# A change to a kernel

A Trainium2 kernel in Tile. Each change is traced through the code before it is run; then its result is given, and at the end why.

## The inputs

From the reference program:

~~~python
D_MODEL = 2048
BATCH = 1
SEQ = 256
DEPTH = 1
HEAD_DIM = 64
N_Q_HEADS = 16
N_KV_HEADS = 2
GQA_GROUP = N_Q_HEADS // N_KV_HEADS
ATTN_WIDTH = N_Q_HEADS * HEAD_DIM
KV_WIDTH = N_KV_HEADS * HEAD_DIM
WINDOW = 128
BLOCK = 128
MIX_WIDTH = D_MODEL
CONV_WIDTH = MIX_WIDTH - ATTN_WIDTH
CONV_GROUP_SIZE = 64
N_CONV_GROUPS = CONV_WIDTH // CONV_GROUP_SIZE
CONV_KERNEL = 31
IN_WIDTH = ATTN_WIDTH + 2 * KV_WIDTH + 2 * CONV_WIDTH
D_FF = 5632
LN_EPS = 1e-5
DEEPNORM_ALPHA = (2.0 * DEPTH) ** 0.25
DEEPNORM_BETA = (8.0 * DEPTH) ** -0.25
ATTN_SCALE = 1.0 / math.sqrt(HEAD_DIM)
kernel_name = "hymba_swa_sink_conformer_conv_macaron_deepnorm"
_drawn_inputs = setup_inputs
def setup_inputs(seed: int = 0) -> dict:
    key = jax.random.key(seed)
    ks = jax.random.split(key, 24)
    L = DEPTH
    nrm = lambda k, shape, s: jax.random.normal(k, shape, jnp.float32) * s
    gain = lambda k, n: 1.0 + nrm(k, (L, n), 0.02)
    return {
        "x": nrm(ks[0], (BATCH, SEQ, D_MODEL), 1.0),
        "ffn1_w_gate": nrm(ks[1], (L, D_MODEL, D_FF), D_MODEL ** -0.5),
        "ffn1_w_up": nrm(ks[2], (L, D_MODEL, D_FF), D_MODEL ** -0.5),
        "ffn1_w_down": nrm(ks[3], (L, D_FF, D_MODEL), D_FF ** -0.5 * DEEPNORM_BETA),
        "ln1_g": gain(ks[4], D_MODEL),
        "ln1_b": nrm(ks[5], (L, D_MODEL), 0.02),
        "w_in": nrm(ks[6], (L, D_MODEL, IN_WIDTH), D_MODEL ** -0.5),
        "b_in": nrm(ks[7], (L, IN_WIDTH), 0.02),
        "attn_sinks": nrm(ks[8], (L, N_Q_HEADS), 0.5),
        "conv_dw_w": nrm(ks[9], (L, CONV_KERNEL, CONV_WIDTH), CONV_KERNEL ** -0.5),
        "conv_dw_b": nrm(ks[10], (L, CONV_WIDTH), 0.02),
        "conv_ln_g": gain(ks[11], CONV_WIDTH),
        "conv_ln_b": nrm(ks[12], (L, CONV_WIDTH), 0.02),
        "w_out": nrm(ks[13], (L, MIX_WIDTH, D_MODEL), MIX_WIDTH ** -0.5 * DEEPNORM_BETA),
        "b_out": nrm(ks[14], (L, D_MODEL), 0.02),
        "ln2_g": gain(ks[15], D_MODEL),
        "ln2_b": nrm(ks[16], (L, D_MODEL), 0.02),
        "ffn2_w_gate": nrm(ks[17], (L, D_MODEL, D_FF), D_MODEL ** -0.5),
        "ffn2_w_up": nrm(ks[18], (L, D_MODEL, D_FF), D_MODEL ** -0.5),
        "ffn2_w_down": nrm(ks[19], (L, D_FF, D_MODEL), D_FF ** -0.5 * DEEPNORM_BETA),
        "ln3_g": gain(ks[20], D_MODEL),
        "ln3_b": nrm(ks[21], (L, D_MODEL), 0.02),
    }
def setup_inputs(seed=0):
    import zlib
    import numpy as np
    out = dict(_drawn_inputs(seed))
    spreads = {}
    factors = {'ln1_g': 2.81,
     'b_in': 6.866,
     'attn_sinks': 48.72,
     'conv_dw_b': 6.252,
     'conv_ln_g': 102.507,
     'conv_ln_b': 102.192,
     'b_out': 29.601,
     'ln2_g': 2.712,
     'ln2_b': 2.874,
     'ln3_g': 23.669,
     'ln3_b': 22.844,
     'ln1_b': 5.714}
    for name, (base, spread) in spreads.items():
        noise = np.random.default_rng([zlib.crc32(name.encode()), seed]).standard_normal(out[name].shape)
        drawn = base * np.exp(spread * noise) if base else spread * noise
        out[name] = __import__('jax').numpy.asarray(drawn.astype(out[name].dtype))
    for name, factor in factors.items():
        out[name] = (out[name] * factor).astype(out[name].dtype)
    return out
~~~

## The kernel

This version passes the check below. Parts that the changes do not touch are left out, as marked.

~~~python
import math
from contextlib import ExitStack
import concourse.bass as bass
import concourse.tile as tile
from concourse import mybir
from concourse._compat import with_exitstack
from concourse.masks import make_identity
F32 = mybir.dt.float32
F32R = mybir.dt.float32r
BF16 = mybir.dt.bfloat16
I32 = mybir.dt.int32
AF = mybir.ActivationFunctionType
ALU = mybir.AluOpType
AX = mybir.AxisListType
PSUM = bass.MemoryType.PSUM
P = 128
D = 2048
S = 256
DFF = 5632
KT = D // P
JT = DFF // P
JA = 24
JG = 2
NC_ = D // 512
HD = 64
NT = 8
CK = 31
ALPHA = 2.0 ** 0.25
SCALE = 1.0 / math.sqrt(HD)
EPS = 1e-5
NEG = -1e30
RSQRT_SEED = float(0x5F3759DF)
RAW_BUFS = 4
RING = 8
LEAD = 7
SKEW = 6
BEHIND = 7
LAST = 8
BC = 6
ORDER = "ccqqccqqccqqcc"
CAP = 1.6
FILL = 4.0
CONV_AT = (1, 3, 1)
HB = 5
TURNS = 4
WARM = 15
POOL_FIRST = (2, 3)
POOL_SPLITS = range(8, 76)
ZB = 5
LN_AT = (
# ... lines 51 to 53 left out
ATT = ((1, 1, 3, 3, 6, 8, 9), (1, 2, 4, 4, 6, 8, 9))
ENGINES = {getattr(mybir.EngineType, e) for e in ("PE", "DVE", "Activation", "Pool", "SP")}
class Steps:
    def __init__(self, nc, pool, sources, head, pooled, xT, x_raw, xcat):
        self.nc, self.pool, self.sources, self.head, self.pooled = nc, pool, sources, head, pooled
        self.xT, self.x_raw, self.xcat = xT, x_raw, xcat
        self.loaded = self.open = self.whole = self.done = self.used = self.now = 0
        self.jobs, self.ready = [], {}
        self.later, self.background, self.backlog = [], None, 0.0
        self.most = len(sources)
        n = KT // 2
        self.order = [g * n + t for t in range(TURNS) for g in range(2)]
        self.order += [g * n + t for g in range(2) for t in range(TURNS, n)]
    def get_x(self, k0, nk):
        k = slice(k0, k0 + nk)
        src = self.xT[k0 // 2].rearrange("p (k n) -> p k n", k=2)
        self.nc.sync.dma_start(self.x_raw[:, k], src)
        self.jobs.append((None, self.x_raw[:, k], self.xcat[:, k]))
    def get(self, raw, n, at, width):
        src = self.sources[n][:, at : at + width] if n >= 4 else self.head[n, at // 512]
        self.nc.sync.dma_start(raw[:, at : at + width], src)
        self.jobs.append((n, raw[:, at : at + width], at))
    def raw(self):
        n = self.loaded
        self.loaded += 1
        self.open += 1
        return self.pool.tile([P, 1024], F32, tag="raw", name=f"raw{n}", bufs=RAW_BUFS)
    def load(self):
        while self.open < RAW_BUFS and self.loaded < len(self.sources):
            n = self.loaded
            if n < 4:
                raws = [self.raw(), self.raw()]
                self.get_x(n, 2)
                for q in range(2):
                    for i in range(2):
                        self.get(raws[i], n + i, q * 512, 512)
                self.jobs += [("free", None, None)] * 2
                continue
            raw = self.raw()
            if n < len(self.order) and self.order[n] < KT // 2:
                self.get_x(2 * self.order[n], 2)
            self.get(raw, n, 0, 1024)
            self.jobs.append(("free", None, None))
    def split(self):
        nc = self.nc
        n, raw, at = self.jobs.pop(0)
        if n is None:
            nc.scalar.copy(at[:, :, 0, :], raw)
            nc.vector.tensor_tensor(out=at[:, :, 1, :], in0=raw, in1=at[:, :, 0, :].bitcast(F32), op=ALU.subtract)
        else:
            if n not in self.ready:
                self.ready[n] = [
                    self.pool.tile([P, 1024], F32R, tag=t, name=f"{t}{n}", bufs=RING) for t in ("hi", "lo")
                ]
            cols = slice(at, at + raw.shape[1])
            hi, lo = (t[:, cols] for t in self.ready[n])
            nc.scalar.copy(hi, raw)
            eng = nc.gpsimd if n in self.pooled else nc.vector
            eng.tensor_tensor(out=lo, in0=raw, in1=hi.bitcast(F32), op=ALU.subtract)
            if eng is nc.vector:
                self.vector(1.16, 1.3)
            if cols.stop == 1024:
                self.whole = n + 1
        while self.jobs and self.jobs[0][0] == "free":
            self.jobs.pop(0)
            self.open -= 1
            self.load()
    def ahead(self, most):
        while most > 0 and self.jobs:
            n = self.jobs[0][0]
            if n is not None and n >= min(self.used + LEAD, self.done + RING, self.most):
                break
            self.split()
            most -= 1
    def take(self):
        n = self.used
        self.used += 1
        while n >= self.whole:
            self.split()
        return self.ready.pop(n)
    def release(self):
        self.done += 1
    def until(self, n=None):
        self.most = len(self.sources) if n is None else self.used + n
    def at(self, delay, work, after=False):
        self.later.append((self.now + delay, after, work))
    def vector(self, us, ready=0.0):
        self.backlog = max(self.backlog, ready) + us
    def tensor(self, us):
        self.backlog = max(0.0, self.backlog - us)
    def tick(self, us):
        self.tensor(us)
        if self.background is not None:
            self.background()
    def step(self, us=2.6):
        self.now += 1
        self.tensor(us)
        for after in (False, True):
            due = [x for x in self.later if x[0] <= self.now and x[1] == after]
            self.later = [x for x in self.later if not (x[0] <= self.now and x[1] == after)]
            for x in due:
                x[2]()
            if not after:
                self.ahead(2)
        if self.background is not None:
            self.background()
@with_exitstack
# ... lines 161 to 163 left out
):
    nc = tc.nc
    const = ctx.enter_context(tc.tile_pool(name="const", bufs=1))
    small = ctx.enter_context(tc.tile_pool(name="small", bufs=4))
    wpool = ctx.enter_context(tc.tile_pool(name="wpool", bufs=1))
    act = ctx.enter_context(tc.tile_pool(name="act", bufs=1))
    psA = ctx.enter_context(tc.tile_pool(name="psA", bufs=2, space=PSUM))
    psB, psC = (ctx.enter_context(tc.tile_pool(name=n, bufs=2, space=PSUM)) for n in ("psB", "psC"))
    xcat = act.tile([P, KT, 2, S], F32R, tag="xcat", name="xcat0")
    sources = []
    def add_ffn(wu, wd):
        for j0, j1 in ((0, JA), (JA, JT)):
            for g in range(j0 // JG, j1 // JG):
                sources.extend(wu[g, q, h] for q in range(4) for h in range(2))
            for c in range(NC_):
                sources.extend(wd[c, g, h] for g in range(j0 // 4, j1 // 4) for h in range(2))
    add_ffn(wu1, wd1)
    first = len(sources)
    sources.extend(win[i, h] for i in range(26) for h in range(2))
    for half in (0, 1):
        for c in range(NC_):
            sources.extend(wout[c, 2 * half + g, h] for g in range(2) for h in range(2))
    second = len(sources)
    add_ffn(wu2, wd2)
    pooled = {first + i for i in POOL_SPLITS}
    for n in (first, second):
        pooled |= {n + i for i in POOL_FIRST}
    pooled.add(second + BEHIND - 1)
    xt = act.tile([P, 2, D], F32, tag="xt", name="xt")
    st = Steps(nc, wpool, sources, head, pooled, xT, xt.rearrange("p b (k n) -> p (b k) n", n=S), xcat)
    st.load()
    ones = act.tile([P, 1024], BF16, tag="z", name="ones", bufs=ZB)
    nc.vector.memset(ones[:, :256], 1.0)
    idle = psA.tile([P, 2, 512], F32, tag="gu", name="idle")
    for _ in range(WARM):
        nc.tensor.matmul(idle[:, 0, :256], ones[:, :P], ones[:, :256], start=True, stop=True)
    ident = const.tile([P, P], F32, name="ident")
    make_identity(nc, ident)
    mask = const.tile([P, 3 * P], BF16, name="mask")
    nc.gpsimd.memset(mask, 0.0)
    for lo_, base, mult, step in ((0, 0, 1, -1), (P, -1, -1, 1), (2 * P, 0, 1, -1)):
# ... lines 205 to 208 left out
    bias = const.tile([P, 26], F32, name="bias")
    cw_sb = const.tile([P, NT, CK], F32, name="cw_sb")
    cp_sb = const.tile([P, 3, NT], F32, name="cp_sb")
    psink = const.tile([P, NT, 2, 2], F32, name="psink")
    nsink = const.tile([P, NT, 2, 2], F32, name="nsink")
    def load_constants():
        nc.sync.dma_start(bias, b_in)
        nc.sync.dma_start(cw_sb, cw)
        nc.sync.dma_start(cp_sb, cpar)
        nc.sync.dma_start(
            psink, sinks.rearrange("t b h -> (t b h)").partition_broadcast(P).rearrange("p (t b h) -> p t b h", t=NT, b=2)
        )
        nc.gpsimd.tensor_scalar(out=nsink, in0=psink, scalar1=-1.0, scalar2=None, op0=ALU.mult)
        nc.gpsimd.tensor_scalar(out=bias[:, 18:], in0=bias[:, 18:], scalar1=0.5, scalar2=None, op0=ALU.mult)
        nc.gpsimd.tensor_scalar(out=cw_sb, in0=cw_sb, scalar1=0.5, scalar2=None, op0=ALU.mult)
    def load_tokens(b):
        nc.sync.dma_start(xt[:, b], x[b * P : (b + 1) * P, :])
        st.at(4, lambda: nc.scalar.mul(xt[:, b], xt[:, b], ALPHA))
    def row_chunk(r, c, name):
        t = act.tile([P, 512], F32, tag="bc", name=name, bufs=BC)
        nc.sync.dma_start(t, rows[r, c * 512 : (c + 1) * 512].partition_broadcast(P))
        return t
    waiting = []
    def settle():
        if waiting:
            waiting.pop(0)()
    def evacuate(ps, b, c, factor, stats, stay=False, at=0):
        width = ps.shape[1]
        x_ = xt[:, b, c * 512 + at : c * 512 + at + width]
        y = ps if stay else x_
        nc.vector.scalar_tensor_tensor(out=y, in0=ps, scalar=factor, in1=x_, op0=ALU.mult, op1=ALU.add)
        st.vector(0.66, 0.3)
        if stats is not None:
            settle()
            w = 512 * NC_ // stats[b].shape[1]
            for g in range(0, width, w):
                nc.vector.bn_stats(out=stats[b][:, (512 * c + at + g) // w, :], in_=y[:, g : g + w])
    def new_stats(name, parts=1):
        tiles = [small.tile([P, NC_ * (1 + b), 6], F32, tag=f"st{b}", name=f"{name}{b}", bufs=1) for b in range(2)]
        return [t[:, : NC_ * (parts if b else 1)] for b, t in enumerate(tiles)]
    def rsqrt(var, y, between=()):
        v = small.tile([P, 1], F32, tag="rs_v", name="rs_v")
        w = small.tile([P, 1], F32, tag="rs_w", name="rs_w")
        t = small.tile([P, 1], F32, tag="rs_t", name="rs_t")
# ... lines 253 to 263 left out
    def norm_to_features(b, stats, par, gcol, xc):
# ... lines 265 to 267 left out
        def turn(c):
            if c % 2 == 0:
                tps.append(psA.tile([P, 2, 4, P], F32, tag="gu", name=f"tp{b}_{c}"))
            tp = tps[c // 2][:, c % 2]
            for k in range(4):
                nc.tensor.transpose(tp[:, k], zs[c][:, k * P : (k + 1) * P], ident)
        def scale(c):
            tp = tps[c // 2][:, c % 2]
            k4, cols = slice(4 * c, 4 * c + 4), slice(b * P, (b + 1) * P)
            full = zs[c].rearrange("p (k n) -> p k n", k=4)
            for k in range(4):
                g, be = (lnp[:, gcol + n, 4 * c + k : 4 * c + k + 1] for n in range(2))
                nc.scalar.activation(full[:, k], tp[:, k], AF.Identity, scale=g, bias=be)
            nc.scalar.copy(xc[:, k4, 0, cols], full)
            waiting.append(lambda: nc.vector.tensor_tensor(
                out=xc[:, k4, 1, cols], in0=full, in1=xc[:, k4, 0, cols].bitcast(F32), op=ALU.subtract
            ))
        def centre(c):
            zs[c] = act.tile([P, 512], F32, tag="z", name=f"z{b}_{c}", bufs=ZB)
            nc.vector.scalar_tensor_tensor(
                out=zs[c], in0=xt[:, b, c * 512 : (c + 1) * 512], scalar=mv[:, 0:1],
                in1=rp.to_broadcast([P, 512]), op0=ALU.subtract, op1=ALU.mult,
            )
# ... lines 291 to 295 left out
        rp = (psB, psC)[b].tile([P, 512], F32, tag="acc", name=f"rp{b}")[:, 0:1]
        nc.vector.tensor_copy(rp, r)
        for at, plan in LN_AT[b].items():
            at += behind - SKEW if b == 1 and at >= SKEW else 0
            for late, names in enumerate(plan.split("|")):
                for name in names.split():
                    work = lambda part=parts[name[0]], c=int(name[1:] or 0): part(c)
                    work() if at == 0 else st.at(at, work, late == 1)
    def residuals(par, row, more, eng, start, every):
        def scale():
            for b in range(2):
                nc.vector.tensor_scalar(
                    out=par[:, b, 3:4], in0=par[:, b, 2:3], scalar1=ALPHA, scalar2=None, op0=ALU.mult
                )
                nc.vector.tensor_scalar(
                    out=par[:, b, 1:2], in0=par[:, b, 0:1], scalar1=par[:, b, 3:4], scalar2=-1.0,
                    op0=ALU.mult, op1=ALU.mult,
                )
# ... lines 314 to 316 left out
            def get(c=c, at=at):
                g, be = row_chunk(row, c, f"rg{row}_{c}"), row_chunk(row + 1, c, f"rb{row}_{c}")
                bo = row_chunk(more, c, f"ro{row}_{c}") if more is not None else None
                ys = [xt[:, b, c * 512 : (c + 1) * 512] for b in range(2)]
                work = [lambda: nc.scalar.mul(be, be, ALPHA)]
                if more is not None:
                    work.append(lambda: eng.tensor_tensor(out=be, in0=be, in1=bo, op=ALU.add))
                for b in range(2):
                    work.append(lambda b=b: nc.scalar.activation(
                        ys[b], ys[b], AF.Identity, scale=par[:, b, 3:4], bias=par[:, b, 1:2]
                    ))
                    work.append(lambda b=b: eng.tensor_tensor(out=ys[b], in0=ys[b], in1=g, op=ALU.mult))
                    work.append(lambda b=b: eng.tensor_tensor(out=ys[b], in0=ys[b], in1=be, op=ALU.add))
                for n, x_ in enumerate(work):
                    st.at(5 + n, x_, True)
            st.at(at, get, True)
    def norm_to_rows(b, stats, par, gb, store, kept):
        mv, r = par[:, b, 0:2], par[:, b, 2:3]
        ys = [xt[:, b, c * 512 : (c + 1) * 512] for c in range(NC_)]
        ins = [kept.get((b, c), [ys[c]]) for c in range(NC_)]
        nc.vector.bn_aggr(out=mv, in_=stats[b].rearrange("p c s -> p (c s)"))
        def parts(c):
            at = 0
            for y in ins[c]:
                yield y, slice(at, at + y.shape[1])
                at += y.shape[1]
        def scaled(c):
            for y, cols in parts(c):
                nc.vector.scalar_tensor_tensor(
                    out=y, in0=y, scalar=mv[:, 0:1], in1=gb[c][0][:, cols], op0=ALU.subtract, op1=ALU.mult
                )
        def last(c):
            for y, cols in parts(c):
                nc.vector.scalar_tensor_tensor(
                    out=ys[c][:, cols], in0=y, scalar=r, in1=gb[c][1][:, cols], op0=ALU.mult, op1=ALU.add
                )
            store(b, c, ys[c], nc.sync)
# ... lines 354 to 356 left out
        else:
            s = small.tile([P, 1], F32, tag="rs_v", name="rs_s")
            w = small.tile([P, 1], F32, tag="rs_w", name="rs_w")
            t = small.tile([P, 1], F32, tag="rs_t", name="rs_t")
            y = small.tile([P, 1], F32, tag="rs_y", name="rs_y")
# ... lines 362 to 374 left out
        else:
# ... lines 376 to 378 left out
            store(b, 0, ys[0], nc.scalar)
    def mm3(ps, s_hi, s_lo, m_hi, m_lo, start, stop):
        nc.tensor.matmul(ps, s_hi, m_hi, start=start, stop=False)
        nc.tensor.matmul(ps, s_hi, m_lo, start=False, stop=False)
        nc.tensor.matmul(ps, s_lo, m_hi, start=False, stop=stop)
    def token_mm(ps, lhs, k0, t, nk, b, w):
        for q in range(2):
            k = 2 * t + q
            at = (slice(None), k0 + k, slice(b * P, (b + 1) * P))
            n = slice(q * 512, (q + 1) * 512)
            mm3(ps, lhs[0][at], lhs[1][at], w[0][:, n], w[1][:, n], k == 0, k == nk - 1)
    def token_mm_part(ps, lhs, t, nk, b, w, low):
        for q in range(2):
            k = 2 * t + q
            at = (slice(None), k, slice(b * P, (b + 1) * P))
            n = slice(q * 512, (q + 1) * 512)
            if low:
                nc.tensor.matmul(ps, lhs[1][at], w[0][:, n], start=False, stop=k == nk - 1)
            else:
                nc.tensor.matmul(ps, lhs[0][at], w[0][:, n], start=k == 0, stop=False)
                nc.tensor.matmul(ps, lhs[0][at], w[1][:, n], start=False, stop=False)
    def token_group(xc, skew):
        lhs = (xc[:, :, 0, :], xc[:, :, 1, :])
        ps = [(psB, psC)[b].tile([P, 512], F32, tag="acc", name=f"grp{b}") for b in range(2)]
        held = []
# ... lines 404 to 424 left out
    def first_groups(xc, done):
        lhs = (xc[:, :, 0, :], xc[:, :, 1, :])
        both = [[p.tile([P, 512], F32, tag="acc", name=f"grp{b}") for b, p in enumerate((psB, psC))]]
        gu = psA.tile([P, 2, 512], F32, tag="gu", name="grp")
        both.append([gu[:, 0], gu[:, 1]])
        n = 0
        while n < len(st.order):
            if n < 2 * TURNS:
                w = [st.take(), st.take()]
                t = st.order[n]
                for q in range(2):
                    for g in range(2):
                        if n + q == 0:
                            begin(both[g], lhs, w[g])
                            continue
                        for b in range(2):
                            k = 2 * t + q
                            at = (slice(None), k, slice(b * P, (b + 1) * P))
                            cols = slice(q * 512, (q + 1) * 512)
                            mm3(both[g][b], lhs[0][at], lhs[1][at], w[g][0][:, cols], w[g][1][:, cols], False, False)
                    if q == 0:
                        st.tick(2.72)
                for g in range(2):
                    st.release()
                    st.step(1.36)
                n += 2
                continue
            g, t = divmod(st.order[n], KT // 2)
            w = st.take()
            for b in range(2):
                token_mm(both[g][b], lhs, 0, t, KT, b, w)
            st.release()
            st.step()
            if t == KT // 2 - 1:
                done(g, both[g])
            n += 1
    def begin(ps, lhs, w):
        for i, (x_, y) in enumerate(((0, 0), (1, 0), (0, 1))):
            for b in range(2):
                nc.tensor.matmul(
                    ps[b], lhs[x_][:, 0, b * P : (b + 1) * P], w[y][:, :512], start=i == 0, stop=False
                )
    def tokens_by_pairs(lhs, k0, nk, factor):
        half = nk // 2
        for c in range(NC_):
            sums = [psB.tile([P, 512], F32, tag="acc", name=f"acc{b}") for b in range(2)]
# ... lines 471 to 484 left out
    def tokens_by(lhs, k0, nk, factor, stats, finish, kept=None, lag=0):
        half = nk // 2
        order = [(c, t) for c in range(NC_) for t in range(half)]
        skew = 0 if finish is None else SKEW if kept is None else LAST
        held, sums, halves = [], {}, []
        for n, (c, t) in enumerate(order):
            if t == 0:
                sums[c] = [psB.tile([P, 512], F32, tag="acc", name="acc0")]
                if kept is not None and c in (1, 2):
                    gu = psA.tile([P, 2, 512], F32, tag="gu", name="acc1")
                    sums[c].append(gu[:, 0])
                    halves.append(gu[:, 1, :256])
                else:
                    sums[c].append(psC.tile([P, 512], F32, tag="acc", name="acc1"))
                if kept is not None and c > 0:
                    kept[1, c] = [sums[c][1]] if c < NC_ - 1 else halves
            w = st.take()
            token_mm(sums[c][0], lhs, k0, t, nk, 0, w)
            if t == half - 1:
                evacuate(sums[c][0], 0, c, factor, stats)
            held.append((c, t, w))
            behind = lag if n < half - 1 else 0 if n < len(order) - skew else len(order)
            while len(held) > behind:
                c1, t1, w1 = held.pop(0)
                token_mm(sums[c1][1], lhs, k0, t1, nk, 1, w1)
                st.release()
            if t == half - 1 and not held:
                evacuate(sums[c][1], 1, c, factor, stats, kept is not None and c > 0)
            if n == len(order) - 1 and skew:
                finish(0)
            st.step()
        for n, (c, t, w) in enumerate(held):
            if kept is not None and n == skew - 2:
                for h, ps in enumerate(halves):
                    for _, t, w in held[n:]:
                        for q in range(2):
                            k = 2 * t + q
                            at = (slice(None), k0 + k, slice(P, 2 * P))
                            m = slice(q * 512 + h * 256, q * 512 + (h + 1) * 256)
                            mm3(ps, lhs[0][at], lhs[1][at], w[0][:, m], w[1][:, m], k == nk - 4, k == nk - 1)
                    evacuate(ps, 1, c, factor, stats, True, h * 256)
                for _ in range(2):
                    st.release()
                finish(1)
                break
            ends = kept is not None and n == skew - 3
            token_mm(sums[c][1], lhs, k0, t, 2 * t + 2 if ends else nk, 1, w)
            if ends:
                evacuate(sums[c][1], 1, c, factor, None)
            st.release()
            if t == half - 1:
                evacuate(sums[c][1], 1, c, factor, stats, kept is not None and c > 0)
            if n == skew - 1:
                finish(1)
            st.step()
    def ffn(xc, tag, skew, begun, prepare, finish, kept=None):
        with tc.tile_pool(name=f"ffn{tag}", bufs=2) as pool:
            for part, (j0, j1) in enumerate(((0, JA), (JA, JT))):
                n = j1 - j0
                hh = pool.tile([P, JA, S], F32R, tag="hh", name=f"hh{part}", bufs=1)
                hl = pool.tile([P, JA, S], F32R, tag="hl", name=f"hl{part}", bufs=1)
                def group(j, ps, hh=hh, hl=hl):
                    ht = pool.tile([P, 2, JG * P], F32, tag="ht", name="ht")
                    hf = pool.tile([P, JG, S], F32, tag="hf", name="hf")
                    for b in range(2):
                        sl = pool.tile([P, JG * P], F32, tag="sl", name="sl")
                        nc.scalar.activation(sl, ps[b][:, : JG * P], AF.Silu)
                        nc.vector.tensor_tensor(out=ht[:, b], in0=sl, in1=ps[b][:, JG * P :], op=ALU.mult)
                    def turn(f):
                        for t in range(4):
                            src = ht[32 * t : 32 * t + 32].rearrange("p b (j f n) -> p f b j n", j=JG, n=32)
                            dst = hf[32 * f : 32 * f + 32].rearrange("p j (b t n) -> p t b j n", b=2, n=32)
                            nc.vector.transpose(dst[:, t], src[:, f])
                    def split():
                        js = slice(j, j + JG)
                        nc.scalar.copy(hh[:, js], hf)
                        nc.vector.tensor_tensor(out=hl[:, js], in0=hf, in1=hh[:, js].bitcast(F32), op=ALU.subtract)
                    for f in range(4):
                        st.at(1 + f, lambda f=f: turn(f), True)
                    st.at(5, split, True)
                j = 0
                if xc is xcat and part == 0:
                    first_groups(xc, lambda g, ps: group(g * JG, ps))
                    begun()
                    j = 2 * JG
                while j < n:
                    first = part == 0 and j == 0
                    group(j, token_group(xc, skew if first else 0))
                    if first:
                        begun()
                    j += JG
                if part == 1:
                    prepare(pool)
                stats = new_stats(f"st{tag}", 1 if kept is None else 2) if part == 1 else None
                tokens_by((hh, hl), 0, n, 0.5, stats, (lambda b: finish(b, stats)) if part == 1 else None,
                          kept if part == 1 else None)
    def params(name):
        return small.tile([P, 2, 4], F32, tag=name, name=name, bufs=1)
    lnp = const.tile([P, 4, KT], F32, name="lnp")
    const.tile([P, 40], F32, name="fill")
    def begun1():
        load_constants()
        nc.sync.dma_start(lnp, ln_cols)
        for b in range(2):
            st.at(8 + 4 * b, lambda b=b: load_tokens(b))
    x1 = act.tile([P, KT, 2, S], F32R, tag="xcat", name="xcat1")
    par1, par2, par3 = params("par1"), params("par2"), params("par3")
    ffn(xcat, "1", 0, begun1, lambda pool: None, lambda b, s: norm_to_features(b, s, par1, 0, x1))
    x2 = mixer(tc, nc, locals())
    rows3, kept = [], {}
    eps = small.tile([P, 1], F32, tag="eps", name="eps", bufs=1)
    nc.gpsimd.memset(eps, EPS)
    def prepare3(pool):
        nc.scalar.activation(small.tile([P, 1], F32, tag="rs_v", name="rs_s"), eps, AF.Sqrt)
        for c in range(NC_):
            g = pool.tile([P, 512], F32, tag="g3", name=f"g3{c}", bufs=NC_)
            nc.sync.dma_start(g, rows[5, c * 512 : (c + 1) * 512].partition_broadcast(P))
            rows3.append((g, row_chunk(6, c, f"b3{c}")))
    def store(b, c, y, queue):
        queue.dma_start(out[b * P : (b + 1) * P, c * 512 : (c + 1) * 512], y)
    ffn(
        x2, "2", BEHIND, lambda: residuals(par2, 3, None, nc.vector, 4, 6), prepare3,
        lambda b, s: norm_to_rows(b, s, par3, rows3, store, kept), kept,
    )
def mixer(tc, nc, env):
    act, small, st = env["act"], env["small"], env["st"]
    psA, psB, psC = env["psA"], env["psB"], env["psC"]
    xt, x1, mm3, tokens_by = env["xt"], env["x1"], env["mm3"], env["tokens_by"]
    bias, cw_sb, cp_sb, nsink, psink = (env[k] for k in ("bias", "cw_sb", "cp_sb", "nsink", "psink"))
    ident, mask = env["ident"], env["mask"]
    blk = [slice(b * P, (b + 1) * P) for b in range(2)]
    with tc.tile_pool(name="mix", bufs=1) as pool:
        mh = pool.tile([P, 2 * NT, S], F32R, name="mh")
        ml = pool.tile([P, 2 * NT, S], F32R, name="ml")
        cv = pool.tile([P, NT, S], F32, name="cv")
        bk = act.tile([P, 512], F32, tag="bc", name="bk", bufs=BC)
        nc.sync.dma_start(bk, env["b_tok"].partition_broadcast(P))
        grp = env["token_group"](x1, SKEW)
        kvq = pool.tile([P, 2, 512], F32, name="kvq")
        kT = pool.tile([P, S], F32, name="kT")
        qTs = {t: pool.tile([P, S], F32, tag="qT", name="qT", bufs=3) for t in range(2)}
# ... lines 626 to 628 left out
        def turn_first():
            tq = psA.tile([P, 2, 512], F32, tag="gu", name="tq")
# ... lines 631 to 659 left out
        def joined(ps, out, bias_col=None):
            part = pool.tile([P, S], F32, tag="sg", name="part", bufs=2)
            nc.scalar.copy(part, ps[:, S:])
            taps(FILL)
            if bias_col is None:
                nc.vector.tensor_tensor(out=out, in0=ps[:, :S], in1=part, op=ALU.add)
            else:
                nc.vector.scalar_tensor_tensor(
                    out=out, in0=ps[:, :S], scalar=bias_col, in1=part, op0=ALU.add, op1=ALU.add
                )
            st.vector(0.45, 0.9)
        hcs = [pool.tile([P, CK - 1 + S], F32, name=f"hc{i}") for i in range(HB)]
# ... lines 672 to 674 left out
        def start(lane, i, hc, taps_, ends):
            acc = psC.tile([P, 512], F32, tag="acc", name="conv")[:, :S]
            last = len(taps_) - 1 if ends else None
            lane.extend((k, n == 0, n == last, i, hc, acc) for n, k in enumerate(taps_))
            return acc
        def fill(lane, other):
            if todo:
                i, hc = todo.pop(0)
                starts.append(i)
                start(lane, i, hc, range(CK), True)
            elif len(starts) == NT and len(other) > 3:
                half = [x_[0] for x_ in other[:-1]][len(other) // 2 :]
                i, hc = other[0][3:5]
                other[:] = [x_ for x_ in other if x_[0] not in half]
                acc = start(lane, i, hc, half, False)
                starts.append(lambda: nc.vector.tensor_tensor(out=cv[:, i], in0=acc, in1=cv[:, i], op=ALU.add))
        def taps(cap=CAP):
            for lane, other in zip(lanes, lanes[::-1]):
                if not lane:
                    fill(lane, other)
            active = [lane for lane in lanes if lane]
            while active and st.backlog < cap:
                for lane in active:
                    tap(*lane.pop(0))
                st.vector((0.52, 0.82)[len(active) - 1])
                active = [lane for lane in active if lane]
            if not any(lanes) and len(starts) > NT:
                starts.pop()()
        def tap(k, first, last, i, hc, acc):
            out, x_, w = cv[:, i] if last else acc, hc[:, k : k + S], cw_sb[:, i, k : k + 1]
            if not first:
                nc.vector.scalar_tensor_tensor(out=out, in0=x_, scalar=w, in1=acc, op0=ALU.mult, op1=ALU.add)
            elif k == 0:
                nc.vector.tensor_scalar(
                    out=out, in0=x_, scalar1=w, scalar2=cp_sb[:, 0, i : i + 1], op0=ALU.mult, op1=ALU.add
                )
            else:
                nc.vector.tensor_scalar(out=out, in0=x_, scalar1=w, scalar2=None, op0=ALU.mult)
        def gate(i, ps):
            sg = pool.tile([P, S], F32, tag="sg", name="sg", bufs=2)
            joined(ps, ps[:, :S])
            nc.scalar.activation(sg, ps[:, :S], AF.Tanh, bias=bias[:, 18 + i : 19 + i], scale=0.5)
            return sg
        def glu(i, ps, sg):
            hc = hcs[i % HB]
            joined(ps, ps[:, :S], bias[:, 10 + i : 11 + i])
            nc.vector.scalar_tensor_tensor(
                out=hc[:, CK - 1 :], in0=sg, scalar=1.0, in1=ps[:, :S], op0=ALU.add, op1=ALU.mult
            )
            st.vector(0.42)
            todo.append((i, hc))
        spans = [slice(0, P), slice(P, 3 * P)]
        def attend(i):
            qT = qTs.pop(i)
            sc = psA.tile([P, 2, 512], F32, tag="gu", name="sc")
# ... lines 730 to 735 left out
            nm = small.tile([P, 2, 2], F32, tag="nm", name="nm")
            sm = small.tile([P, 2, 2], F32, tag="sm", name="sm")
            pr = pool.tile([P, 2, 3 * P], F32, tag="pr", name="pr", bufs=2)
            pT = pool.tile([P, 2, 3 * P], F32, tag="pT", name="pT", bufs=2)
# ... lines 740 to 756 left out
            def exps():
                for h in range(2):
                    for b in range(2):
                        nc.scalar.activation(
                            pr[:, h, spans[b]], sc[:, h, spans[b]], AF.Exp, bias=nm[:, b, h : h + 1], scale=SCALE,
                            accum_out=sm[:, b, h : h + 1],
                        )
                nc.scalar.activation(se, sk, AF.Exp)
            def shares():
                nc.vector.tensor_tensor(out=sm, in0=se, in1=sm, op=ALU.add)
                nc.vector.reciprocal(sm, sm)
                st.vector(0.4, 0.5)
            def divide():
                for h in range(2):
                    for b in range(2):
                        nc.scalar.mul(pr[:, h, spans[b]], pr[:, h, spans[b]], sm[:, b, h : h + 1])
            def turn():
                tp = psA.tile([P, 2, 512], F32, tag="gu", name="tp")
                for h in range(2):
                    for n in range(3):
                        nc.tensor.transpose(
                            tp[:, h, n * P : (n + 1) * P], pr[:, h, n * P : (n + 1) * P], ident
                        )
                nc.scalar.copy(pT, tp[:, :, : 3 * P])
                st.tensor(0.7)
                tps.append(tp)
            def values():
                o = tps[0][:, :, 3 * P :]
                st.tensor(0.9)
                rows = [slice(h * HD, (h + 1) * HD) for h in range(2)]
                for n, (ob, vb, start, stop) in enumerate(((0, 0, True, True), (1, 0, True, False), (1, 1, False, True))):
                    for h, r in enumerate(rows):
                        nc.tensor.matmul(o[r, ob], v[vb][:, r], pT[:, h, n * P : (n + 1) * P], start=start, stop=stop)
            def keep():
                o = tps[0][:, :, 3 * P :]
                m = [x_[:, i].rearrange("p (b n) -> p b n", b=2) for x_ in (mh, ml)]
                nc.scalar.copy(m[0], o)
                nc.vector.tensor_tensor(out=m[1], in0=o, in1=m[0].bitcast(F32), op=ALU.subtract)
                st.vector(0.4, 1.0)
# ... lines 796 to 799 left out
        st.background = taps
        nconv, nq = 0, 2
        for kind in ORDER:
            ps = psB.tile([P, 512], F32, tag="acc", name=f"in_{kind}")
            features(ps)
            if kind == "c":
                sg = gate(nconv, ps)
                st.step(1.13)
                ps = psB.tile([P, 512], F32, tag="acc", name="in_a")
# ... lines 809 to 811 left out
            else:
                qTs[nq] = pool.tile([P, S], F32, tag="qT", name="qT", bufs=3)
# ... lines 814 to 819 left out
        def channel_norm(b):
            tk = psA.tile([P, 2, 512], F32, tag="gu", name="tk")
            cst = small.tile([P, 2, 6], F32, tag="cst", name="cst")
            mv = small.tile([P, 2], F32, tag="mv", name=f"cmv{b}")
            r = small.tile([P, 1], F32, tag="cr", name=f"cr{b}")
# ... lines 825 to 828 left out
            def normed():
                for c in range(2):
                    nc.vector.bn_stats(out=cst[:, c], in_=tk[:, c])
                nc.vector.bn_aggr(out=mv, in_=cst.rearrange("p c s -> p (c s)"))
                env["rsqrt"](mv[:, 1:2], r)
                for c in range(2):
                    nc.vector.tensor_scalar(
                        out=cv[:, 4 * c : 4 * c + 4, blk[b]], in0=tk[:, c].rearrange("p (i n) -> p i n", i=4),
                        scalar1=mv[:, 0:1], scalar2=r, op0=ALU.subtract, op1=ALU.mult,
                    )
            def swish():
                zt = psA.tile([P, 2, 512], F32, tag="gu", name="zt")
                for i in range(NT):
                    nc.tensor.transpose(zt[:, i // 4, (i % 4) * P : (i % 4 + 1) * P], cv[:, i, blk[b]], ident)
                for c in range(2):
                    sw = act.tile([P, 4, P], F32, tag="z", name="sw", bufs=ZB)
# ... lines 845 to 855 left out
        def conv_end():
            if any(lanes) or todo:
                return taps()
            st.background = None
            channel_norm(0)
            st.at(CONV_AT[2], lambda: channel_norm(1))
        st.background = conv_end
# ... lines 863 to 867 left out
        stats = env["new_stats"]("stm")
        x2 = act.tile([P, KT, 2, S], F32R, tag="xcat", name="xcat2")
# ... lines 870 to 873 left out
def _layout(inputs):
    import numpy as np
    f = {k: np.asarray(v) for k, v in inputs.items()}
    x = f["x"][0]
    def cols(w, n):
        return halves(w.reshape(KT, P, n, P).transpose(2, 1, 0, 3).reshape(n, P, KT * P))
    def halves(w):
        return w.reshape(w.shape[:-1] + (2, 1024)).swapaxes(-2, -3)
    def rows_of(w):
        n = w.shape[0] // (4 * P)
        m = w.shape[1] // 512
        return w.reshape(n, 4, P, m, 512).transpose(3, 0, 2, 1, 4).reshape(m, n, P, 2048)
    def steps_of(w):
        return halves(rows_of(w))
    def up(g, u):
        both = [w.reshape(D, JT // JG, 1, JG * P) for w in (g, u)]
        return steps_of(np.concatenate(both, axis=2).reshape(D, 2 * DFF))
# ... lines 891 to 896 left out
    for kind in ORDER:
# ... lines 898 to 931 left out
def kernel(**inputs):
# ... lines 933 to 937 left out
    for name, a in _layout(inputs).items():
        a = np.ascontiguousarray(a)
        arrays[f"in_{name}"] = a
        args.append(nc.dram_tensor(f"in_{name}", a.shape, mybir.dt.from_np(a.dtype), kind="ExternalInput").ap())
    args.append(nc.dram_tensor("out_0", (S, D), F32, kind="ExternalOutput").ap())
# ... lines 943 to 948 left out
~~~

## The check

Each version is built for the chip and then run in the instruction-level simulator with its race detector on. The run must end, and the outputs must be finite and agree with the reference within bounds. A version can fail by a data race, a semaphore race, a deadlock, NaN or inf, wrong values, a read of memory that it has not written, or a refusal by the build. The simulator fills memory that was never written with NaN and refuses most reads of bytes that still belong to an earlier tile. Tile gives a tile its slot at its first write; tiles of one tag take their slots in the order in which the code first writes them, while other ready work may be reordered; a deadlock over slots is found when the kernel is built. The race detector takes semaphore waits and drains, with what follows from them, as order. Queue order serves between TensorE's matmuls and transposes, except in the row-tile case below; on another engine it does not order a compute instruction's write after an earlier compute instruction's read, whatever the distance. It also counts as data races, when nothing orders them, two engines on one PSUM bank and 32-partition quadrant, reads included; two matmuls from different row tiles of one tiling mode into one bank and quadrant; and two Pool instructions in which different Q7 cores both read or both write the same 16 partitions, the cores being counted from each operand's start partition. A wait on an engine's compute instruction covers its earlier compute instructions. Most reads of SBUF or PSUM bytes last written under another tensor's name are refused, padding included.

## Change 1, to the kernel above

~~~diff
--- before.py
+++ after.py
@@ -19,7 +19,9 @@
 DFF = 5632
 KT = D // P
 JT = DFF // P
-JA = 24
+PARTS = ((0, 16), (16, 32), (32, 44))
+KINDS = ("SSCSSCSC", "SSCSSCSC", None)
+BLOCKS = {"S": 7, "C": 4}
 JG = 2
 NC_ = D // 512
 HD = 64
@@ -57,7 +59,7 @@
     def __init__(self, nc, pool, sources, head, pooled, xT, x_raw, xcat):
         self.nc, self.pool, self.sources, self.head, self.pooled = nc, pool, sources, head, pooled
         self.xT, self.x_raw, self.xcat = xT, x_raw, xcat
-        self.loaded = self.open = self.whole = self.done = self.used = self.now = 0
+        self.loaded = self.open = self.opened = self.whole = self.done = self.used = self.now = 0
         self.jobs, self.ready = [], {}
         self.later, self.background, self.backlog = [], None, 0.0
         self.most = len(sources)
@@ -89,15 +91,62 @@
                         self.get(raws[i], n + i, q * 512, 512)
                 self.jobs += [("free", None, None)] * 2
                 continue
+            if isinstance(self.sources[n], tuple):
+                if self.opened == 2:
+                    return
+                self.load_set(n)
+                continue
             raw = self.raw()
             if n < len(self.order) and self.order[n] < KT // 2:
                 self.get_x(2 * self.order[n], 2)
             self.get(raw, n, 0, 1024)
             self.jobs.append(("free", None, None))
+    def load_set(self, n):
+        raws = [self.raw(), self.extra.tile([P, 1024], F32, tag="rawx", name=f"rawx{n}", bufs=2)]
+        self.opened += 1
+        self.loaded += 3
+        for raw, src in zip(raws, self.sources[n][0]):
+            self.nc.sync.dma_start(raw, src)
+        self.jobs += [(n + i, raws, work) for i, work in ((0, self.plain), (1, self.sums), (1, self.second), (2, self.third), (3, self.fourth))]
+    def pair(self, n):
+        self.ready[n] = [self.pool.tile([P, 1024], F32R, tag=t, name=f"{t}{n}", bufs=RING) for t in ("hi", "lo")]
+        return self.ready[n]
+    def parted(self, n, raw, eng, us):
+        hi, lo = (t[:, : raw.shape[1]] for t in self.pair(n))
+        self.nc.scalar.copy(hi, raw)
+        eng.tensor_tensor(out=lo, in0=raw, in1=hi.bitcast(F32), op=ALU.subtract)
+        if eng is self.nc.vector:
+            self.vector(us, 1.3)
+        self.whole = n + 1
+    def plain(self, n, raws):
+        self.parted(n, raws[0], self.nc.gpsimd, 0)
+    def sums(self, n, raws):
+        a, b = ([r[:, :512], r[:, 512:]] for r in raws)
+        t = self.extra.tile([P, 1024], F32, tag="sum", name=f"sum{n}", bufs=1)
+        self.sum = t
+        sub = self.nc.vector.tensor_tensor
+        sub(out=t[:, :512], in0=b[0], in1=a[0], op=ALU.subtract)
+        sub(out=b[0], in0=b[1], in1=b[0], op=ALU.subtract)
+        sub(out=t[:, 512:], in0=b[1], in1=t[:, :512], op=ALU.subtract)
+        self.vector(2.07, 0.3)
+    def second(self, n, raws):
+        self.parted(n, raws[1], self.nc.vector, 1.16)
+        self.opened -= 1
+    def third(self, n, raws):
+        self.parted(n, self.sum, self.nc.vector, 1.16)
+    def fourth(self, n, raws):
+        a = raws[0][:, 512:]
+        self.nc.vector.tensor_tensor(out=a, in0=a, in1=self.sum[:, 512:], op=ALU.subtract)
+        self.vector(0.69, 0.3)
+        self.parted(n, a, self.nc.gpsimd, 0)
+        self.open -= 1
     def split(self):
         nc = self.nc
         n, raw, at = self.jobs.pop(0)
-        if n is None:
+        if callable(at):
+            at(n, raw)
+            self.load()
+        elif n is None:
             nc.scalar.copy(at[:, :, 0, :], raw)
             nc.vector.tensor_tensor(out=at[:, :, 1, :], in0=raw, in1=at[:, :, 0, :].bitcast(F32), op=ALU.subtract)
         else:
@@ -172,11 +221,17 @@
     xcat = act.tile([P, KT, 2, S], F32R, tag="xcat", name="xcat0")
     sources = []
     def add_ffn(wu, wd):
-        for j0, j1 in ((0, JA), (JA, JT)):
+        for (j0, j1), kinds in zip(PARTS, KINDS):
             for g in range(j0 // JG, j1 // JG):
                 sources.extend(wu[g, q, h] for q in range(4) for h in range(2))
-            for c in range(NC_):
-                sources.extend(wd[c, g, h] for g in range(j0 // 4, j1 // 4) for h in range(2))
+            pairs = [divmod(t, 2) for t in range(j0 // 2, j1 // 2)]
+            if kinds is None:
+                sources.extend(wd[c, g, h] for c in range(NC_) for g, h in pairs)
+                continue
+            for c in range(0, NC_, 2):
+                for kind, (g, h) in zip(kinds, pairs):
+                    both = (wd[c, g, h], wd[c + 1, g, h])
+                    sources.extend(both if kind == "C" else [(both, i) for i in range(4)])
     add_ffn(wu1, wd1)
     first = len(sources)
     sources.extend(win[i, h] for i in range(26) for h in range(2))
@@ -537,15 +592,93 @@
             if n == skew - 1:
                 finish(1)
             st.step()
+    def by_sums(hh, hl, kinds, factor):
+        firsts = [sum(BLOCKS[k] for k in kinds[:t]) for t in range(len(kinds))]
+        final = kinds.rindex("S")
+        for c in range(0, NC_, 2):
+            one, seven = (p.tile([P, 512], F32, tag="acc", name="sum") for p in (psB, psC))
+            mid = psA.tile([P, 2, 512], F32, tag="gu", name="sum")
+            two, four = (p.tile([P, 512], F32, tag="acc", name="sum") for p in (psB, psC))
+            end = psA.tile([P, 2, 512], F32, tag="gu", name="sum")
+            bank = {1: one, 7: seven, 5: mid[:, 0], 6: mid[:, 1], 2: two, 4: four, 3: end[:, 0], 0: end[:, 1]}
+            uses = {k: kinds.count("S") for k in (1, 5, 6, 7)}
+            uses |= {k: kinds.count("S") + 2 * kinds.count("C") for k in (2, 3, 4)} | {0: 2 * kinds.count("C")}
+            left = dict(uses)
+            ys = {(i, j): xt[:, 1 - i, (c + j) * 512 : (c + j + 1) * 512] for i in range(2) for j in range(2)}
+            tmp = {}
+            def product(k, block, w, half):
+                cols = slice(half * 512, (half + 1) * 512)
+                left[k] -= 1
+                mm3(
+                    bank[k], hh[:, block], hl[:, block], w[0][:, cols], w[1][:, cols],
+                    left[k] == uses[k] - 1, left[k] == 0,
+                )
+            def add(out, k, other):
+                nc.vector.scalar_tensor_tensor(
+                    out=out, in0=bank[k], scalar=factor, in1=other, op0=ALU.mult, op1=ALU.add
+                )
+                st.vector(0.66, 0.3)
+            def shared():
+                tmp.update((k, act.tile([P, 512], F32, tag="z", name="part", bufs=ZB)) for k in range(4))
+                nc.scalar.mul(tmp[0], bank[1], factor)
+                add(tmp[1], 6, tmp[0])
+                add(tmp[2], 7, tmp[1])
+                add(tmp[3], 5, tmp[1])
+                add(ys[1, 1], 5, ys[1, 1])
+                for at, k in (((0, 0), 0), ((0, 1), 3), ((1, 0), 2), ((1, 1), 2)):
+                    nc.gpsimd.tensor_tensor(out=ys[at], in0=ys[at], in1=tmp[k], op=ALU.add)
+            for t, kind in enumerate(kinds):
+                a = firsts[t]
+                ends = t == len(kinds) - 1
+                if kind == "S":
+                    u0 = st.take()
+                    product(1, a, u0, 0)
+                    st.ahead(1)
+                    u1 = st.take()
+                    product(7, a + 5, u1, 0)
+                    st.ahead(1)
+                    u2 = st.take()
+                    product(5, a + 3, u2, 0)
+                    product(6, a + 4, u2, 1)
+                    st.step(2.7)
+                    product(2, a + 2, u0, 1)
+                    st.release()
+                    st.release()
+                    st.ahead(1)
+                    product(3, a + 6, u1, 1)
+                    st.release()
+                    u3 = st.take()
+                    product(4, a + 1, u3, 0)
+                    st.release()
+                    if t == final:
+                        shared()
+                    st.step(2.0)
+                else:
+                    for i, (p, q) in enumerate(((2, 4), (3, 0))):
+                        w = st.take()
+                        for k, blocks in ((p, (1, 3)), (q, (0, 2))):
+                            for half in range(2):
+                                product(k, a + blocks[half], w, half)
+                        st.release()
+                        if ends:
+                            for k, at in ((p, (0, i)), (q, (1, i))):
+                                add(ys[at], k, ys[at])
+                        st.step()
+                if ends and kind == "S":
+                    for k, at in ((2, (0, 0)), (4, (1, 0)), (3, (0, 1)), (0, (1, 1))):
+                        if uses[k]:
+                            add(ys[at], k, ys[at])
     def ffn(xc, tag, skew, begun, prepare, finish, kept=None):
         with tc.tile_pool(name=f"ffn{tag}", bufs=2) as pool:
-            for part, (j0, j1) in enumerate(((0, JA), (JA, JT))):
+            st.extra = pool
+            for part, ((j0, j1), kinds) in enumerate(zip(PARTS, KINDS)):
                 n = j1 - j0
-                hh = pool.tile([P, JA, S], F32R, tag="hh", name=f"hh{part}", bufs=1)
-                hl = pool.tile([P, JA, S], F32R, tag="hl", name=f"hl{part}", bufs=1)
-                def group(j, ps, hh=hh, hl=hl):
-                    ht = pool.tile([P, 2, JG * P], F32, tag="ht", name="ht")
-                    hf = pool.tile([P, JG, S], F32, tag="hf", name="hf")
+                ends = part == len(PARTS) - 1
+                blocks = 2 * n if kinds is None else sum(BLOCKS[k] for k in kinds)
+                hh, hl = (pool.tile([P, blocks, P], F32R, tag=t, name=f"{t}{part}", bufs=1) for t in ("hh", "hl"))
+                def group(j, ps, hh=hh, hl=hl, kinds=kinds):
+                    ht = pool.tile([P, 2, JG * P], F32, tag="ht", name="ht", bufs=1)
+                    hf = pool.tile([P, JG, S], F32, tag="hf", name="hf", bufs=1)
                     for b in range(2):
                         sl = pool.tile([P, JG * P], F32, tag="sl", name="sl")
                         nc.scalar.activation(sl, ps[b][:, : JG * P], AF.Silu)
@@ -555,13 +688,27 @@
                             src = ht[32 * t : 32 * t + 32].rearrange("p b (j f n) -> p f b j n", j=JG, n=32)
                             dst = hf[32 * f : 32 * f + 32].rearrange("p j (b t n) -> p t b j n", b=2, n=32)
                             nc.vector.transpose(dst[:, t], src[:, f])
+                    h4 = hf.rearrange("p j (b n) -> p (j b) n", n=P)
+                    s4 = ht.rearrange("p b (j n) -> p (b j) n", n=P)
+                    t = j // JG
+                    a = 2 * j if kinds is None else sum(BLOCKS[k] for k in kinds[:t])
+                    def parted(at, src, eng):
+                        hi, lo = (x_[:, at : at + src.shape[1]] for x_ in (hh, hl))
+                        nc.scalar.copy(hi, src)
+                        eng.tensor_tensor(out=lo, in0=src, in1=hi.bitcast(F32), op=ALU.subtract)
                     def split():
-                        js = slice(j, j + JG)
-                        nc.scalar.copy(hh[:, js], hf)
-                        nc.vector.tensor_tensor(out=hl[:, js], in0=hf, in1=hh[:, js].bitcast(F32), op=ALU.subtract)
+                        if kinds is None or kinds[t] == "C":
+                            return parted(a, h4, nc.vector)
+                        for o, x_, y, op in (
+                            (0, h4[:, 0], h4[:, 2], ALU.add), (2, h4[:, 1], h4[:, 0], ALU.subtract),
+                            (1, s4[:, 0], h4[:, 1], ALU.subtract), (3, h4[:, 3], s4[:, 1], ALU.subtract),
+                        ):
+                            nc.vector.tensor_tensor(out=s4[:, o], in0=x_, in1=y, op=op)
+                        parted(a, h4[:, 1:], nc.gpsimd)
+                        parted(a + 3, s4, nc.gpsimd)
                     for f in range(4):
                         st.at(1 + f, lambda f=f: turn(f), True)
-                    st.at(5, split, True)
+                    st.at(4, split, True)
                 j = 0
                 if xc is xcat and part == 0:
                     first_groups(xc, lambda g, ps: group(g * JG, ps))
@@ -573,11 +720,13 @@
                     if first:
                         begun()
                     j += JG
-                if part == 1:
-                    prepare(pool)
-                stats = new_stats(f"st{tag}", 1 if kept is None else 2) if part == 1 else None
-                tokens_by((hh, hl), 0, n, 0.5, stats, (lambda b: finish(b, stats)) if part == 1 else None,
-                          kept if part == 1 else None)
+                if kinds is not None:
+                    by_sums(hh, hl, kinds, 0.5)
+                    continue
+                prepare(pool)
+                stats = new_stats(f"st{tag}", 1 if kept is None else 2)
+                lhs = [x_.rearrange("p (j b) n -> p j (b n)", b=2) for x_ in (hh, hl)]
+                tokens_by(lhs, 0, n, 0.5, stats, lambda b: finish(b, stats), kept)
     def params(name):
         return small.tile([P, 2, 4], F32, tag=name, name=name, bufs=1)
     lnp = const.tile([P, 4, KT], F32, name="lnp")
@@ -597,7 +746,7 @@
     def prepare3(pool):
         nc.scalar.activation(small.tile([P, 1], F32, tag="rs_v", name="rs_s"), eps, AF.Sqrt)
         for c in range(NC_):
-            g = pool.tile([P, 512], F32, tag="g3", name=f"g3{c}", bufs=NC_)
+            g = act.tile([P, 512], F32, tag="z", name=f"g3{c}", bufs=ZB)
             nc.sync.dma_start(g, rows[5, c * 512 : (c + 1) * 512].partition_broadcast(P))
             rows3.append((g, row_chunk(6, c, f"b3{c}")))
     def store(b, c, y, queue):
~~~

### Trace

1. The hunks in order.
- Constants: `JA` goes; `PARTS`, `KINDS`, `BLOCKS` arrive.
- `Steps`: `opened`; `load_set` with tag `rawx` (2) and `sums` with tag `sum` (1); `pair`, `parted` and five jobs per set; a `callable(at)` branch in `split`.
- `add_ffn`: three parts, and `(both, i)` tuples for "S".
- `by_sums`: all 8 PSUM banks, four `z` tiles per column pair, `xt`.
- `ffn`: `hh`/`hl` as `[P, blocks, P]`, `ht`/`hf` with bufs=1, a new `split` at delay 4.
- Tail of `ffn`: `tokens_by` for the last part only.
- `prepare3`: `g3` moves to tag `z`.

2. Source counting. `load_set` runs `self.raw()` (loaded +1) and then `self.loaded += 3`, so 4 per set, matching `[(both, i) for i in range(4)]`. After a step to the next entry, `sources[n]` is either the i=0 tuple or an AP. Per column pair there are 5·4 + 3·2 = 26 sources; `by_sums` takes 4 per S and 2 per C, also 26. `pairs` for (16, 32) is t = 8..15, and for (32, 44) is t = 16..21, with `divmod(t, 2)` as g, h. `first` and `second` are computed lengths, so `pooled` follows.

3. Can `split` pop an empty list? `opened` drops in `second` and `open` in `fourth`; `self.load()` follows each call. Empty jobs means open = opened = 0, and the last such call would have loaded more. `callable(at)` meets an int, an AP or a bound method. In `take`, `whole` is set by `parted` in source order; `sums` carries n+1 without setting it, and the loop goes on to `second`. Closed.

4. Slots of `raw`, `rawx` and `sum`. A third `rawx` is not written until `opened` falls, after the last reader in `second`. `sum` is read last in `fourth`, before the next set's `sums`. `raws[0]` is read by `plain` (Activation, Pool), then rewritten in place by `fourth` on DVE; Tile orders that WAR. All first writes follow the readers of the slot they need.

5. The weight algebra. With a = chunk c and b = chunk c+1, B11 = a0, B21 = a1, B12 = b0, B22 = b1.
- `t[:, :512]` = B12−B11 = T1.
- `b[0]` = B22−B12 = T3, written after T1 has read it.
- `t[:, 512:]` = B22−T1 = T2.
- `fourth` gives B21−T2 = −T4.
So u0 = [B11, B21], u1 = [T3, B22], u2 = [T1, T2], u3 = [−T4], only 512 columns written. `product(4, a + 1, u3, 0)` reads half 0 only, so no unwritten byte is read.

6. The token algebra. `h4` index is 2j+b. `ys` uses `xt[:, 1 - i]`, so row 1 is b=1: A11 = h4[1], A12 = h4[3], A21 = h4[0], A22 = h4[2]. `s4[0]` = A21+A22 = S1; `s4[2]` = A11−A21 = S3; `s4[1]` = S1−A11 = S2; `s4[3]` = A12−S2 = S4. Blocks are a..a+2 = A11, A22, A12 and a+3..a+6 = S1, S2, S3, S4.
Products: 1 = A11·B11, 7 = S3·T3, 5 = S1·T1, 6 = S2·T2, 2 = A12·B21, 3 = S4·B22, 4 = −A22·T4. These are Winograd's seven.

7. Recombination. `shared` gives tmp1 = P1+P6, tmp2 = +P7, tmp3 = tmp1+P5. Then C11 gets P1 and bank 2; C12 gets tmp3 and bank 3; C21 gets tmp2 and bank 4, whose sign is already turned; C22 gets tmp2, P5 and bank 0. C blocks are A21, A11, A22, A12: p uses (1, 3) = row 1 and q uses (0, 2) = row 2, into the right banks. With final = 6 and the ending C at t = 7, each bank is added exactly once. Right.

8. Accumulation flags. `uses` is 5 for banks 1, 5, 6, 7; 5+6 = 11 for 2, 3, 4; 6 for bank 0. The first call has left = uses−1, so start; the last has left = 0, so stop. Each group has its own 2 KiB bank, so `first_mm` cannot clear another group's bits, which the Trainium skill's PSUM page says happens only within one bank and quadrant.

9. PSUM slots. First writes in psB: `one`, then `two`. In psC: `seven`, then `four`. In psA: `mid`, then `end` (via product 3). All match the tile() order. On the second pair, `one` can take the slot read out in `shared`; `two` waits for the final add. No cycle. Bank 1 is read by Activation and 5, 6, 7 by DVE, all after their stop; Pool touches only SBUF `tmp` and `ys`.

10. The ring. In an S, two releases come after product 2, while u1 is still needed by product 3. Is a live tile overrun? u0 and u2 have had their last reads. Even at n+9 the live ones are n+1 and n+3..n+9, which is 8 in 8 slots.

11. `ht` and `hf` with bufs=1. In `first_groups`, `done(0)` comes at step N and `done(1)` after step N+4's work. Turns fall at N+1..N+4 and `split` at N+4, appended after turn 3, so it runs after it. All accesses precede the next `ht` write in code. With the old delay 5 they would not have. The `s4` overwrite of `ht` follows all four turns.

12. Are blocks written before use? The last group's split is 4 steps after the group. Two S blocks give 4 steps; block t=7 comes later still. In part 3, t=5 follows five steps. Good.

13. `tokens_by` now has half = 6. Without `kept`, skew 6 holds exactly c=3, t=0..5; finish(1) comes at index 5. With `kept`, skew 8 holds (2,4), (2,5), (3,0)..(3,5). Does crossing a chunk break it? At index 1, t=5 evacuates c=2 with `stay`. At index 5, (3,3), `token_mm` gets nk = 8 and stops at k=7. At index 6, the halves run k = 8..11, with start at nk−4 = 8 and stop at 11. Eight weights are held in 8 slots. All covered. The b=1 statistics of c=2 are written before finish(1).

14. `xt` readiness. In ffn1 tokens are loaded at steps 8 and 12 and scaled 4 later; six further groups precede `by_sums`. In ffn2 residuals begin at 4 and are spaced by 6, before seven more groups finish. `token_group` and parts of `residuals` are left out, but the eight takes per group are fixed by the sources.

15. Space. The `ffn` pool in ffn2 was 24+24+4+4+2+8 = 66 KiB. It is now 23.5+23.5+2+2+2+8+4 = 65 KiB, in both FFNs. `z` keeps its 2 KiB slots.

16. Tag `z` late. Four `tmp` tiles per pair fit in five and free after the Pool adds. Four `g3` tiles then stay live; no printed `z` write follows them in ffn2. `norm_to_rows` is partly left out.

17. Legality. Pool operands are SBUF and start at partition 0, so no cores cross. DVE adds have one PSUM input. `hh.rearrange` rejoins adjacent dims.

18. Weighing. No fault was found. The riskiest access is the single-buffered `ht` reused as `s4`; it is closed by `st.at(4, split, True)` together with the four steps between the two `done` calls. The extra additions of Winograd's form cost a few roundings in fp32, small beside usual bounds. The forecast is that the version passes.

Verdict before the run: it passes the check (chance of passing: 85 in 100).

### Result

The version passed the check.

## Why change 1 passed

A near version deadlocked:

~~~text
DeadlockException: Deadlock detected!
Tile ht_531 (needed by I-535, InstTensorTensor from kernel.py::685) is waiting for a slot of tag 'ht' (without tag= or offset=, a tile's tag is its name) of pool 'ffn1' (bufs=1); all of that tag's slots are held by ht_429.
Tile raw27_565 (needed by I-566, InstDMACopy from kernel.py::76) is waiting for a slot of tag 'raw' of pool 'wpool' (bufs=4); all of that tag's slots are held by raw23_459, raw24_481, raw25_503, raw26_525.
If the tiles on a line above must be live at the same time, raise bufs= for their tag or give some of them another tag.
  line 1092, in kernel: with tile.TileContext(nc) as tc:
~~~

From that version to this one:

~~~diff
--- before.py
+++ after.py
@@ -709,5 +709,5 @@
                     for f in range(4):
                         st.at(1 + f, lambda f=f: turn(f), True)
-                    st.at(5, split, True)
+                    st.at(4, split, True)
                 j = 0
                 if xc is xcat and part == 0:
~~~

The tightest place is the reuse of `ht`, now `bufs=1`, whose bytes `split` reuses through `s4`. In `first_groups`, entries 8 to 11 of `st.order` finish group 0 and entries 12 to 15 finish group 1. Each runs `st.step()` before `done`. If `now` is N at `done(0)`, the turns are due at N+1 to N+4, and `done(1)` runs just after step N+4. With `st.at(4, split, True)` the split also runs in step N+4, after the fourth turn since it was appended later, so the last access to group 0's `ht` precedes the next `ht` write in code.

With `st.at(5, split, True)` group 0's split falls in step N+5, after group 1's multiply has asked for the slot. The message shows this: `ht_531`, needed by I-535, an InstTensorTensor, waits for `ht_429`. The `raw27_565` wait is likely a consequence.

Before the change, delay 5 was harmless: `ht` and `hf` had two buffers and `split` did not touch `ht`.

On a chip. No chip run of this version is shown, and a pass in the simulator leaves that open.

The trace in hindsight. Step 11 decided it: it counted four steps between the two `done` calls and said "With the old delay 5 they would not have", which is what the near version's run shows.

Step 7 is too broad in "each bank is added exactly once": it holds for banks 2, 4, 3 and 0, which the ending C adds, but bank 5 is added twice, by `add(tmp[3], 5, tmp[1])` and `add(ys[1, 1], 5, ys[1, 1])`, and bank 1 enters through `nc.scalar.mul`. The sums are still right, because both C12 and C22 need product 5.

Steps 14 and 16 rest partly on left-out code (`token_group`, `residuals`, `norm_to_rows`). So does step 11 for groups after the first two. The pass settles these for the simulator.

To carry over. When a change makes a tile single-buffered and lets delayed work reuse it, count the steps from that work's last access to the next first write of the tag, at the place where two groups finish closest together.
